# A change to a kernel

A Trainium2 kernel in raw Bass. Each change is traced through the code before it is run; then its result is given, and at the end why.

## The inputs

From the reference program:

~~~python
D_MODEL = 1024
BATCH = 1
SEQ = 512
DEPTH = 1
CHUNK = 128
RET_HEADS = 4
RET_DK = 128
RET_DV = 256
RET_QK_W = RET_HEADS * RET_DK
RET_V_W = RET_HEADS * RET_DV
SGU_GROUPS = 4
SGU_W = 1024
SGU_GW = SGU_W // SGU_GROUPS
D_FF = 2816
CONV_W = 3
ROPE_BASE = 10000.0
EPS = 1e-6
IN_SPLITS = (RET_QK_W, RET_QK_W, RET_V_W, RET_V_W, SGU_W, SGU_W, D_MODEL, D_MODEL)
IN_W = sum(IN_SPLITS)
HEAD_DIM = 64
A_HEADS = 8
A_KV_HEADS = 2
IDX_HEADS = 8
IDX_DIM = 64
TOPK_MAX = 256
B_HEADS = 8
B_KV_HEADS = 2
WINDOW = 128
Q_BLOCK = 128
D_FF_2 = 4 * D_MODEL
ROPE_THETA = 10000.0
RMS_EPS = 1e-6
LN_EPS = 1e-6
A_Q = A_HEADS * HEAD_DIM
A_KV = A_KV_HEADS * HEAD_DIM
IDX_Q = IDX_HEADS * IDX_DIM
B_Q = B_HEADS * HEAD_DIM
B_KV = B_KV_HEADS * HEAD_DIM
SPLIT_SIZES = (A_Q, A_KV, A_KV, IDX_Q, IDX_DIM, IDX_HEADS, B_Q, B_KV, B_KV, D_MODEL, D_MODEL)
D_IN = sum(SPLIT_SIZES)
_drawn_inputs = setup_inputs
def setup_inputs(seed=0):
    out = dict(first_inputs(seed))
    for name, value in second_inputs(seed + 1).items():
        if name != "x":
            out[name + "_2"] = value
    return out
def setup_inputs(seed=0):
    import zlib
    import numpy as np
    out = dict(_drawn_inputs(seed))
    spreads = {}
    factors = {'sgu_ln_b': 3.733,
     'b_spatial': 4.121,
     'conv_b': 3.042,
     'attn_norm_w_2': 8.0,
     'idx_k_norm_w_2': 8.0,
     'idx_k_norm_b_2': 8.0,
     'sinks_2': 41.012,
     'mlp_norm_w_2': 4.093,
     'final_norm_w_2': 8.05}
    for name, (base, spread) in spreads.items():
        noise = np.random.default_rng([zlib.crc32(name.encode()), seed]).standard_normal(out[name].shape)
        drawn = base * np.exp(spread * noise) if base else spread * noise
        out[name] = __import__('jax').numpy.asarray(drawn.astype(out[name].dtype))
    for name, factor in factors.items():
        out[name] = (out[name] * factor).astype(out[name].dtype)
    return out
~~~

## The kernel

This version passes the check below. Parts that the changes do not touch are left out, as marked.

~~~python
import concourse.bass as bass
from concourse import mybir
from contextlib import ExitStack
P = 128
D = 1024
S = 512
NT = S // P
KT = D // P
RET_H, RET_DK, RET_DV = 4, 128, 256
SGU_G = 4
FF = 2816
FB = FF // P
FF2 = 4096
HD = 64
HEADS, KV_HEADS = 8, 2
TOPK = min(256, S // 4)
EPS = 1e-6
# ... lines 18 to 33 left out
TILE = [0, 1, 2, 3, 3, 2, 1, 0]
# ... lines 35 to 43 left out
def attention_events():
    events = []
    for s in range(PAIRS + 7):
# ... lines 47 to 57 left out
        for n, at in enumerate(PARTS):
            if at == s:
                events.append(("part", n))
    return events
def has_ticket(kind, n):
    if kind == "part":
        return part_of(n)[2] == part_of(n)[3] - 1
    return kind != "values"
EVENTS = attention_events()
# ... lines 67 to 73 stand in the diff
           ("index1", 8), ("g_b_0", 1), ("index2", 8), ("g_b_1", 1), ("index3", 8), ("g_b_2", 1), ("b_T", 5),
           ("g_b_3", 5), ("a_q", 4), ("g_a", GA_IN), ("attention", len(TICKETED)), ("y_a", 8),
           ("out2", 8), ("h4", 8),
           ("up2_0", 16), ("down2_0", 8), ("up2_1", 16), ("down2_1", 8)]
UNITS = [("qkvg", 12), ("sv", 4), ("u", 4), ("a_ret", 4), ("y_ret", 4), ("a_sgu", 4), ("y_sgu", 4),
# ... lines 79 to 82 left out
    at, out = 0, {}
# ... lines 84 to 87 left out
T0, N_TICKETS = starts(TICKETS)
ROTATING, COLUMN_BANK, VALUES_BANK = 5, 5, 6
def banks():
    out, rotating = [], 0
    for t in range(N_TICKETS):
# ... lines 93 to 95 left out
        elif TICKETED[n][0] == "part":
            out.append(COLUMN_BANK)
        else:
            out.append(rotating % ROTATING)
            rotating += 1
    return out
# ... lines 102 to 108 stand in the diff
NEXT = {"out1": "up1", "down1": "kv_iq", "out2": "up2_0"}
def slot_tables():
    slot, free = {u: u % 2 for u in range(N_UNITS)}, {u: u for u in range(N_UNITS)}
    for phase, u in JOINT.items():
        slot[u], slot[u + 1] = (phase, 0), u % 2
        free[u], free[u + 1] = u - 1, u
        if phase in NEXT:
            slot[u + 2], slot[u + 3] = (u + 1) % 2, (phase, 1)
# ... lines 117 to 122 stand in the diff
    return T0["attention"] + TICKETED.index((kind, n))
def column_ticket(which, c):
    return event("part", next(n for n in range(len(PARTS)) if part_of(n)[:2] == (which, c) and has_ticket("part", n)))
B_KV = [T0["b_kv_0"], T0["b_kv_0"] + 1, T0["b_kv_1"], T0["b_kv_1"] + 1]
G_B = [T0["g_b_0"], T0["g_b_1"], T0["g_b_2"]] + [T0["g_b_3"] + n for n in range(5)]
G_A = [T0["g_a"] + c for c in range(GA_IN)] + [column_ticket(0, c) for c in range(GA_IN, KT)]
Y_B = [column_ticket(1, c) for c in range(KT)]
OTB_AT = 40
HI_AT = {1: U0["y_b"], GA_PARTS + 1: U0["y_b"] + 1, GA_PARTS + 9: U0["y_a"]}
def completion_order():
    order = list(range(N_TICKETS))
    for phase, h in (("out1", "h2"), ("down1", "h3"), ("out2", "h4")):
        o, h, k = T0[phase], T0[h], T0["kv_iq"]
        after = [o, o + 1, o + 2, o + 3, o + 4, h, h + 1, o + 5, o + 6, h + 2, h + 3, o + 7]
# ... lines 137 to 142 left out
class Count:
    def __init__(self, engine, sem):
        self.engine, self.sem, self.n = engine, sem, 0
    def up(self, instruction):
        instruction.then_inc(self.sem, 1)
        self.n += 1
    def wait(self):
        if self.n:
            self.engine.wait_ge(self.sem, self.n)
    def take(self, n=1):
        self.n += n
        self.engine.wait_ge(self.sem, self.n)
def two_blocks(nc: bass.Bass, a, out: bass.AP):
# ... lines 156 to 160 left out
    with ctx:
        BASE = (nc.sbuf_base + 31) // 32 * 32
        KB = 1024
        def at(name, shape, offset, dt=f32):
            return nc.alloc_sbuf_tensor_at(name, shape, dt, offset=int(BASE + offset))
        x = at("x", [P, NT, D], 0)
        hT_hi = at("hT_hi", [P, KT, S], 16 * KB, f32r)
        hT_lo = at("hT_lo", [P, KT, S], 32 * KB, f32r)
        h_added = at("h_added", [P, KT, S], 16 * KB)
        h_rows = at("h_rows", [P, KT, S], 32 * KB)
        raw = at("raw", [P, 2, UNIT], 48 * KB)
        w_hi = at("w_hi", [P, 2, UNIT], 64 * KB, f32r)
        w_lo = at("w_lo", [P, 2, UNIT], 80 * KB, f32r)
        gain = at("gain", [P, 2, D], 96 * KB)
        mask = at("mask", [P, NT, S], 96 * KB)
        small0 = 104 * KB
        ident = at("ident", [P, P], small0)
# ... lines 178 to 181 left out
        A = small0 + 3776 + 832
        eps = cells[:, 0:1]
        rms = cells[:, 160:168]
        rstd = cells[:, 168:176]
        sq = cells[:, 4:8]
# ... lines 187 to 196 left out
        silu_g = at("silu_g", [P, NT, D], A + 16 * KB)
        qk = at("qk", [P, 2, NT, S], A + 32 * KB)
# ... lines 199 to 203 left out
        decay = at("decay", [P, 3, STRIP], A + 80 * KB)
        o_stat = at("o_stat", [P, 88], A + int(92.5 * KB))
        sv_stat = at("sv_stat", [P, 72], A + 87 * KB)
        spatial_T = at("spatial_T", [P, SGU_G, P], A + int(90.5 * KB))
# ... lines 208 to 213 stand in the diff
        oT_hi = at("oT_hi", [P, KT, S], A, f32r)
        oT_lo = at("oT_lo", [P, KT, S], A + 16 * KB, f32r)
        yT_hi = at("yT_hi", [P, KT, S], A + 32 * KB, f32r)
# ... lines 217 to 265 left out
        out_rows = at("out_rows", [P, NT, D], A + 72 * KB)
# ... lines 267 to 274 left out
        ps = ctx.enter_context(nc.psum_tensor("ps", [P, 8, S], f32))
        def sem(name):
            return ctx.enter_context(nc.semaphore(name))
        x_loaded = [sem(f"x_loaded{t}") for t in range(NT)]
        tables_loaded = sem("tables_loaded")
        gains_loaded = sem("gains_loaded")
        raw_loaded = [sem(f"raw_loaded{s}") for s in range(2)]
# ... lines 282 to 288 stand in the diff
        dve_step = sem("dve_step")
        act_step = sem("act_step")
        eps_set = sem("eps_set")
# ... lines 292 to 298 left out
        ident_loaded = sem("ident_loaded")
# ... lines 300 to 305 left out
        qk_rotated = sem("qk_rotated")
# ... lines 307 to 333 left out
        out_made = sem("out_made")
        stored = sem("stored")
        def bank(t):
            return ps[:, BANK[t], :]
        def await_psum(engine, t, i=0):
            engine.wait_ge(psum_ready, i * 8 + (ORDER[t] + 1))
        def await_evacuated(engine, t, i=0):
            engine.wait_ge(evacuated[BANK[t]], i + (TURN[t] + 1))
        block = ctx.enter_context(nc.Block())
        @block.sync
        def _(sp):
            def load(u, src, k, i=0, per=0):
                if u >= 2 or per:
                    sp.wait_ge(unit_split, i * (2 * per) + 2 * (u - 1))
                if len(src.shape) == 4:
                    dst = raw[:, u % 2, :].rearrange("p (k h n) -> p k h n", k=k, h=2)
                    parts = [(dst[:, :, h, :], src[:, :, h, :]) for h in range(2)]
# ... lines 351 to 364 stand in the diff
                w = rows(name)
# ... lines 366 to 375 stand in the diff
                tables_loaded, 16)
            sp.dma_start(sink, a["sinks"][0, :].partition_broadcast(P)).then_inc(tables_loaded, 16)
            sp.dma_start(spatial[:, :, :], a["w_spatial"].rearrange("g p q -> p g q")).then_inc(tables_loaded, 16)
            sp.dma_start(conv_rows[:, 0:3, :], a["conv_w"].rearrange("t (j c) -> j t c", c=P)).then_inc(
                tables_loaded, 16)
            sp.dma_start(conv_rows[:, 3, :], a["conv_b"].rearrange("(j c) -> j c", c=P)).then_inc(tables_loaded, 16)
# ... lines 382 to 422 left out
            for phase, name in (("y_b", "w_branch_b"), ("y_a", "w_branch_a")):
                for j in range(2):
                    load(U0[phase] + j, rows(name)[:, :, j * 512:j * 512 + 512], 4)
            long("out2", "w_out2", 4)
            w_up2 = rows("w_up2")
            for half in range(2):
                with sp.Fori(0, 4) as i:
                    for j in range(2):
# ... lines 431 to 459 stand in the diff
                if u % 2:
                    split(u)
                    u += 1
                with pool.Fori(0, (end - u) // 2) as i:
                    for s in range(2):
                        split(u + s, i)
                if (end - u) % 2:
# ... lines 467 to 473 stand in the diff
                split(u)
            split_all(U0["up1"] + 2, JOINT["down1"])
            for u in range(JOINT["down1"], U0["kv_iq"]):
                split(u)
# ... lines 478 to 491 left out
        def _(pe):
            h_in = Count(pe, h_made)
            def claim(t, i=0):
                if TURN[t]:
                    pe.wait_ge(evacuated[BANK[t]], i + TURN[t])
            def three(dst, a_hi, a_lo, b_hi, b_lo, start, stop):
                first = nc.tensor.matmul(dst, a_hi, b_hi, start=start, stop=False)
                nc.tensor.matmul(dst, a_hi, b_lo, start=False, stop=False)
                return first, nc.tensor.matmul(dst, a_lo, b_hi, start=False, stop=stop)
            def weights(u, k, n, i=0, per=0, wait=True):
                if wait:
                    pe.wait_ge(unit_split, i * (2 * per) + 2 * (u + 1))
                pair = slot_of(u + per)
                return [w[:, 0:k * n].rearrange("p (k n) -> p k n", k=k) for w in pair]
            def first_two_T(u, t, phase):
                for half in range(2):
                    for tt in (2 * half, 2 * half + 1):
                        await_h(phase, tt)
                    tok = slice(half * S // 2, (half + 1) * S // 2)
                    for c in range(4):
                        hi, lo = weights(u + c // 2, KT, 256, wait=half == 0 and c % 2 == 0)
# ... lines 513 to 516 left out
                        cc = slice(c % 2 * P, (c % 2 + 1) * P)
                        for kk in range(KT):
                            first, last = three(ps[:, BANK[t + c], tok], hi[:, kk, cc], lo[:, kk, cc],
                                                hT_hi[:, kk, tok], hT_lo[:, kk, tok], kk == 0, kk == KT - 1)
                            if half == 0 and c % 2 == 0 and kk == 0:
                                first.then_inc(unit_started, 1)
                        if half == 1:
                            last.then_inc(psum_ready, 1)
            def column(u, t, k, n, c, r_hi, r_lo, i=0, per=0, ready=None):
                hi, lo = weights(u, k, n, i, per, wait=c == 0)
                claim(t, i)
                for kk in range(k):
                    if ready:
                        ready(kk)
                    cc = slice(c * P, (c + 1) * P)
                    first, last = three(bank(t), hi[:, kk, cc], lo[:, kk, cc], r_hi[:, kk, :],
                                        r_lo[:, kk, :], kk == 0, kk == k - 1)
                    if c == 0 and kk == 0:
                        first.then_inc(unit_started, 1)
                last.then_inc(psum_ready, 1)
# ... lines 537 to 552 stand in the diff
                        claim(t + tt, i)
                    tok = slice(tt * P, (tt + 1) * P)
                    for kk in range(k):
                        first, last = three(ps[:, BANK[t + tt], 0:n], hT_hi[:, k0 + kk, tok],
                                            hT_lo[:, k0 + kk, tok], hi[:, kk, :], lo[:, kk, :],
                                            start and kk == 0, stop and kk == k - 1)
                        if tt == 0 and kk == 0:
                            first.then_inc(unit_started, 1)
                    if stop:
                        last.then_inc(psum_ready, 1)
            def unit_L(u, t, k0, l_hi, l_lo, start, stop, ready):
                hi, lo = weights(u, 2, D)
                for kk in range(2):
                    ready(k0 + kk)
                for tt in range(NT):
                    tok = slice(tt * P, (tt + 1) * P)
                    for half in range(2):
                        if start:
                            claim(t + 2 * tt + half)
                        for kk in range(2):
                            cc = slice(half * 512, half * 512 + 512)
                            first, last = three(bank(t + 2 * tt + half), l_hi[:, k0 + kk, tok],
                                                l_lo[:, k0 + kk, tok], hi[:, kk, cc], lo[:, kk, cc],
                                                start and kk == 0, stop and kk == 1)
                            if tt == 0 and half == 0 and kk == 0:
                                first.then_inc(unit_started, 1)
                        if stop:
                            last.then_inc(psum_ready, 1)
            def last_two_L(u, t, k0, l_hi, l_lo, ready, phase):
                both = [weights(u + j, 2, D, wait=j == 1) for j in range(2)]
                for kk in range(4):
                    ready(k0 + kk)
                for tt in range(NT):
                    tok = slice(tt * P, (tt + 1) * P)
                    for half in range(2):
                        cc = slice(half * 512, half * 512 + 512)
                        for kk in range(4):
                            hi, lo = both[kk // 2]
                            first, last = three(bank(t + 2 * tt + half), l_hi[:, k0 + kk, tok], l_lo[:, k0 + kk, tok],
                                                hi[:, kk % 2, cc], lo[:, kk % 2, cc], False, kk == 3)
                            if tt == 0 and half == 0 and kk % 2 == 0:
                                first.then_inc(unit_started, 1)
                        last.then_inc(psum_ready, 1)
# ... lines 596 to 605 left out
            def transposes(t, blocks, width=P):
                claim(t)
                for n, src in enumerate(blocks):
                    k = src.shape[0]
                    last = nc.tensor.transpose(ps[:, BANK[t], n * width:n * width + width], src, ident[0:k, 0:k])
                last.then_inc(psum_ready, 1)
            def h_transposes(phase, tt):
                h_in.take()
# ... lines 614 to 649 stand in the diff
            held = {}
            for kind, h in RETENTION:
                if kind == "scores":
                    for mb in range(NT):
                        claim(t)
                        nc.tensor.matmul(bank(t), kT[:, h, mb * P:(mb + 1) * P], qT[:, h, :],
# ... lines 656 to 658 left out
                else:
                    for mb in range(NT):
                        await_evacuated(pe, held[h, mb])
                    for pair in range(2):
                        claim(t)
                        for nn in range(2):
                            n0 = (2 * pair + nn) * P
                            for mb in range(NT):
                                last = nc.tensor.matmul(ps[:, BANK[t], nn * 256:nn * 256 + 256],
# ... lines 668 to 670 left out
                        last.then_inc(psum_ready, 1)
# ... lines 672 to 682 left out
            for c in range(KT):
                t = T0["mix"] + c
                claim(t)
                for n in range(NT):
                    last = nc.tensor.matmul(ps[:, BANK[t], n * P:(n + 1) * P], sv[:, n, c * P:(c + 1) * P],
                                            spatial_T[:, c // 2, :], start=True, stop=True)
                last.then_inc(psum_ready, 1)
            narrow("a_ret", hT_hi, hT_lo)
            for tt in range(NT):
                await_h("o_T", tt)
# ... lines 693 to 695 left out
            long("out1", 4, mT_hi, mT_lo, ready=lambda k: pe.wait_ge(lo_made, KT + k + 1), after="h2")
# ... lines 697 to 705 left out
            long("down1", FB // 2, f_hi, f_lo, ready=lambda k: pe.wait_ge(f_made, k + 1),
                 after="h3")
            def head_pairs(src, tt, t):
                transposes(t, [src[:, tt, r * P:(r + 1) * P] for r in range(4)])
            def await_tickets(base, n):
                for t in range(base, base + n):
                    await_evacuated(pe, t)
# ... lines 713 to 763 left out
            def column_part(n):
# ... lines 765 to 775 left out
                for kk in range(k * part // parts, k * (part + 1) // parts):
                    first, last = three(bank(t), hi[:, kk, col], lo[:, kk, col], r_hi[:, kk, :], r_lo[:, kk, :],
                                        kk == 0, kk == k - 1)
                    if cc == 0 and kk == 0:
                        first.then_inc(unit_started, 1)
                if part == parts - 1:
                    last.then_inc(psum_ready, 1)
# ... lines 783 to 787 left out
            for kind, s in EVENTS:
# ... lines 789 to 806 left out
                k0 = 0 if branch else max(tt - 1, 0)
                nk = tt + 1 - k0
                if kind == "logits":
                    t = event("logits", s)
                    q, k = (qT_a, kT_a) if branch else (qT_b, kT_b)
                    if branch and s == NT * HEADS:
                        for n in range(5):
                            await_evacuated(pe, event("a_T", n))
                    claim(t)
                    nc.tensor.matmul(ps[:, BANK[t], 0:nk * P], q[:, h % 4, tt * P:(tt + 1) * P],
                                     k[:, h // 4, k0 * P:(tt + 1) * P], start=True, stop=True).then_inc(psum_ready, 1)
# ... lines 818 to 820 left out
                else:
                    value = dsa_value if branch else swa_value
                    b = VALUES_BANK + turn % 2
                    if h == 0 and turn < 2:
                        await_evacuated(pe, max(t for t in range(T0["attention"]) if BANK[t] == b))
                    elif h == 0:
                        pe.wait_ge(o2_made, turn - 1)
                    await_evacuated(pe, event("probs_T", s))
                    for n in range(nk):
                        last = nc.tensor.matmul(ps[:, b, h * HD:(h + 1) * HD], probs_T[:, s % 2, n * P:(n + 1) * P],
                                                value(k0 + n, h // 4), start=n == 0, stop=n == nk - 1)
                    last.then_inc(values_made, 1)
            for turn in range(NT, 2 * NT):
                await_evacuated(pe, event("out_T", turn))
            for j in range(2):
                unit_T(U0["y_a"] + j, T0["y_a"] + 4 * j, 4, 512, oTa_hi, oTa_lo)
            long("out2", 4, m2_hi, m2_lo, ready=lambda k: pe.wait_ge(lo_made, 2 * KT + NT + k + 1), after="h4")
            for half in range(2):
                t, u = T0[f"up2_{half}"], U0[f"up2_{half}"]
                if half == 0:
                    first_two_T(u, t, "h4")
                for j in range(2 if half == 0 else 0, 8):
# ... lines 843 to 849 stand in the diff
            return FIRST_STEPS if kind == "none" else STEPS
        @block.scalar
        def _(act):
            step = Count(act, act_step)
            rms_out = Count(act, rms_made)
            x_added_in = Count(act, x_added)
            hi_out = Count(act, hi_made)
            hot_in = Count(act, hot)
            def evacuate(t, dst, func, src=None):
                await_psum(act, t)
# ... lines 860 to 866 stand in the diff
            def load_gain(n, src):
                act.dma_start(gain[:, n, :], src.partition_broadcast(P)).then_inc(gains_loaded, 16)
            def boundary(kind, tin, tout):
                step.up(nc.scalar.activation(sq[:, 1:2], eps, ACT.Sqrt))
                for which, tt in steps(kind):
                    tok = slice(tt * P, (tt + 1) * P)
                    rms_out.wait()
                    if which == "A" and kind == "norm":
                        b = BANK[tin + 2 * tt]
                        await_psum(act, tin + 2 * tt + 1)
                        step.up(nc.scalar.activation(h_added[:, :, tok],
                                                     ps[:, b:b + 2, :].rearrange("p b (k n) -> p (b k) n", k=4),
                                                     ACT.Square, accum_out=sq[:, 0:1]))
# ... lines 880 to 885 stand in the diff
                        elif kind == "plain":
                            for half in range(2):
                                await_evacuated(act, tin + 2 * tt + half)
                        else:
                            x_added_in.take()
                        squares = out_rows[:, tt, :] if tout is None else h_rows[:, :, tok]
                        row = x[:, tt, :] if tout is None else x[:, tt, :].rearrange("p (k n) -> p k n", k=KT)
                        step.up(nc.scalar.activation(squares, row, ACT.Square, accum_out=sq[:, 3:4]))
# ... lines 894 to 901 stand in the diff
                            await_psum(act, t)
# ... lines 903 to 908 stand in the diff
                     ps[:, BANK[T0["conv_cols"]], 0:8 * FB].rearrange("p (t j) -> p t j", t=4))
            evacuate(T0["spatial_T"], spatial_T[:, :, :], ACT.Copy,
                     bank(T0["spatial_T"]).rearrange("p (g q) -> p g q", g=SGU_G))
# ... lines 912 to 918 left out
            await_evacuated(act, T0["h1"] + 7)
            load_gain(0, a["sgu_ln_g"])
            load_gain(1, a["sgu_ln_b"])
# ... lines 922 to 935 stand in the diff
                    t += NT
                    continue
                if h + 2 < RET_H:
                    decay_exp(h + 2)
                for pair in range(2):
                    evacuate(t, o[:, 2 * pair:2 * pair + 2, h, :], ACT.Copy,
                             bank(t).rearrange("p (n e) -> p n e", n=2))
                    t += 1
            act.wait_ge(o_stats, NT * RET_H)
            nc.scalar.activation(o_stat[:, 60:76], o_stat[:, 13:45:2], ACT.Sqrt, bias=eps).then_inc(o_rms, 1)
# ... lines 946 to 948 left out
            await_evacuated(act, T0["ret"] + 19)
            act.dma_start(spatial_b[:, :, :].rearrange("p g q -> p (g q)"),
                          a["b_spatial"].rearrange("g q -> (g q)").partition_broadcast(P)).then_inc(
                              spatial_b_loaded, 16)
            act.wait_ge(sv_stats, NT)
            nc.scalar.activation(sv_stat[:, 64:68], sv_stat[:, 49:57:2], ACT.Sqrt, bias=eps).then_inc(sv_rms, 1)
# ... lines 955 to 981 left out
            await_evacuated(act, T0["h2"] + 7)
            load_gain(0, a["g_post_ffn"])
            load_gain(1, a["attn_norm"])
            def up_unit(j, i=0):
# ... lines 986 to 988 left out
                for c in range(2):
                    await_psum(act, t + c, i)
                    col = i * 4 + (j + c * FB)
                    nc.scalar.activation(taps[:, j % 2, c, :], bank(t + c), ACT.Identity,
                                         bias=conv[:, 3, bass.ds(col, 1)],
                                         scale=conv[:, 1, bass.ds(col, 1)]).then_inc(centre, 1)
                if j or not isinstance(i, int):
                    give_hi(U0["up1"] + j + 2, i, 4)
                await_evacuated(act, t, i)
# ... lines 998 to 1087 left out
            for kind, s in EVENTS:
                if kind == "logits":
# ... lines 1090 to 1094 left out
                    nc.scalar.activation(probs[:, s % 4, 0:nk * P], probs[:, s % 4, 0:nk * P], ACT.Exp,
                                         bias=nm[:, turn % 2, h:h + 1], scale=-1.0,
                                         accum_out=rs[:, turn % 2, h:h + 1]).then_inc(probs_made, 1)
# ... lines 1098 to 1111 left out
                elif kind == "out_T":
                    t = event("out_T", s)
                    view = bank(t).rearrange("p (k n) -> p k n", k=4)
                    tok = slice(TILE[s] * P, (TILE[s] + 1) * P)
# ... lines 1116 to 1126 left out
                elif kind == "part":
                    which, c, part, parts = part_of(s)
# ... lines 1129 to 1134 left out
            await_evacuated(act, event("logits", PAIRS - 1))
# ... lines 1136 to 1149 left out
            for half in range(2):
                for i in range(2):
                    for j in range(8):
                        t = T0[f"up2_{half}"] + j
                        await_evacuated(act, t, i)
                        nc.scalar.activation(f2_t[:, j % 4, :], f2_t[:, j % 4, :], ACT.Square).then_inc(squared, 1)
                        act.wait_ge(squared, i * 8 + (16 * half + j + 1))
                        nc.scalar.activation(f2_hi[:, bass.ds(i * 8 + j, 1), :], f2_t[:, j % 4:j % 4 + 1, :],
                                             ACT.Copy).then_inc(f2_hi_made, 1)
                        u = U0[f"up2_{half}"] + 4 * i + j // 2 + 2
                        if j % 2 and u != U0["up2_0"] + 2:
                            give_hi(u)
                after = U0["up2_1"] if half == 0 else N_UNITS
# ... lines 1163 to 1168 stand in the diff
            rms_in = Count(dve, rms_made)
            h_out = Count(dve, h_made)
            hi_in = Count(dve, hi_made)
            hot_out = Count(dve, hot)
            lo_out = Count(dve, lo_made)
            V = nc.vector
            def boundary(kind, tin, tout, post, pre):
                for which, tt in steps(kind):
                    c = 2 * tt + (which == "B")
                    tok = slice(tt * P, (tt + 1) * P)
                    if which == "A" and kind == "norm":
# ... lines 1180 to 1182 left out
                        for half in range(2):
                            t = tin + 2 * tt + half
                            V.scalar_tensor_tensor(h_added[:, 4 * half:4 * half + 4, tok],
# ... lines 1186 to 1188 left out
                                                   ALU.mult, ALU.mult).then_inc(evacuated[BANK[t]], 1)
                        for half in range(2):
                            await_evacuated(dve, tin + 2 * tt + half)
                        row = x[:, tt, :].rearrange("p (k n) -> p k n", k=KT)
                        V.tensor_tensor(row, row, h_added[:, :, tok], ALU.add).then_inc(x_added, 1)
                    elif which == "A" and kind == "plain":
                        for half in range(2):
                            t = tin + 2 * tt + half
# ... lines 1197 to 1202 stand in the diff
                            dve.wait_ge(x_loaded[tt], 16)
                        elif kind == "plain":
                            for half in range(2):
                                await_evacuated(dve, tin + 2 * tt + half)
                        step.up(V.reciprocal(rstd[:, c:c + 1], rms[:, c:c + 1]))
                        step.wait()
                        if tout is None:
                            V.scalar_tensor_tensor(out_rows[:, tt, :], x[:, tt, :], rstd[:, c:c + 1], gain[:, pre, :],
# ... lines 1211 to 1222 stand in the diff
                            dst = (slice(None), slice(4 * half, 4 * half + 4), slice(tt * P, (tt + 1) * P))
                            hi_in.take()
                            V.tensor_tensor(hT_lo[dst], bank(t).rearrange("p (k n) -> p k n", k=4),
                                            hT_hi[dst].bitcast(f32), ALU.subtract).then_inc(evacuated[BANK[t]], 1)
            def low(u, n=UNIT):
                hi, lo = slot_of(u)
                dve.wait_ge(hi_given, hi_count(u))
# ... lines 1230 to 1237 stand in the diff
            step.up(V.tensor_scalar(nsink, sink, -1.0, None, ALU.mult))
            step.wait()
            V.tensor_tensor(gm[1], gm[0], lg, ALU.min).then_inc(gamma_arg, 1)
            dve.wait_ge(gamma_exp, 1)
            step.up(V.tensor_scalar(gm[3], gm[2], 2.0, None, ALU.add))
# ... lines 1243 to 1263 left out
            def rope(src, dst, heads, half, table, tt, tmp, tile_of, count):
# ... lines 1265 to 1273 left out
                last = V.tensor_tensor(tb, t4[:, :, ::-1, :], s, ALU.mult)
                if tile_of is None:
                    step.up(last)
                else:
                    last.then_inc(evacuated[BANK[tile_of]], 1)
                    await_evacuated(dve, tile_of)
# ... lines 1280 to 1286 left out
            def decay_args(h):
# ... lines 1288 to 1292 left out
                V.tensor_tensor(decay[:, h % 2, :], decay[:, h % 2, :], decay[:, 2, :], ALU.add).then_inc(decay_arg, 1)
# ... lines 1294 to 1654 left out
~~~

## The check

Each version is built for the chip and then run in the instruction-level simulator with its race detector on. The run must end, and the outputs must be finite and agree with the reference within bounds. A version can fail by a data race, a semaphore race, a deadlock, NaN or inf, wrong values, a read of memory that it has not written, or a refusal by the build. The simulator fills memory that was never written with NaN and refuses most reads of bytes that still belong to an earlier tile.

## Change 1, to the kernel above

~~~diff
--- before.py
+++ after.py
@@ -67,7 +67,7 @@
 TICKETED = [e for e in EVENTS if has_ticket(*e)]
 RETENTION = [("scores", 0), ("scores", 1), ("values", 0), ("scores", 2), ("values", 1),
              ("scores", 3), ("values", 2), ("values", 3)]
-TICKETS = [("h1", 8), ("conv_cols", 1), ("spatial_T", 1), ("qkvg", 24), ("qk_T", 8), ("ret", 24), ("sv", 8),
+TICKETS = [("h1", 8), ("conv_cols", 1), ("spatial_T", 1), ("qkvg", 20), ("qk_T", 8), ("g_end", 4), ("ret", 24), ("sv", 8),
            ("u", 8), ("o_T", 8), ("mix", 8), ("a_ret", 8), ("y_ret", 8), ("a_sgu", 8), ("y_sgu", 8),
            ("out1", 8), ("h2", 8), ("up1", 2 * FB), ("down1", 8), ("h3", 8),
            ("kv_iq", 4), ("iq_ik", 4), ("b_q", 4), ("b_kv_0", 2), ("i_T", 5), ("b_kv_1", 2),
@@ -102,7 +102,6 @@
 BANK = banks()
 TURN = [BANK[:t].count(BANK[t]) for t in range(N_TICKETS)]
 U0, N_UNITS = starts(UNITS)
-WARM = 12
 UNIT = 2048
 GIVEN = [0, *range(U0["out1"], N_UNITS)]
 JOINT = {phase: U0[phase] + n - 2 for phase, n in (("out1", 4), ("down1", FB // 2), ("out2", 4), ("down2_1", 8))}
@@ -117,6 +116,8 @@
             free[u + 2], free[u + 3], free[u + 4] = u + 1, u + 1, u + 3
     return slot, free
 SLOT, FREE = slot_tables()
+def raw_count(u):
+    return 32 * (u // 2 + u % 2)
 def hi_count(u):
     return sum((v in GIVEN) == (u in GIVEN) for v in range(u + 1))
 def event(kind, n):
@@ -208,6 +209,7 @@
         spatial = at("spatial", [P, SGU_G, P], A)
         conv_rows = at("conv_rows", [2 * FB, 4, P], A + 2 * KB)
         sv = at("sv", [P, NT, D], A + 48 * KB)
+        idle = at("idle", [P, P + S], A + 48 * KB, f32r)
         uT = at("uT", [P, KT, S], A + 64 * KB)
         spatial_b = at("spatial_b", [P, SGU_G, P], A + 80 * KB)
         mix_t = at("mix_t", [P, 2, S], A + 82 * KB)
@@ -282,7 +284,13 @@
         unit_hi = sem("unit_hi")
         hi_given = sem("hi_given")
         unit_split = sem("unit_split")
-        first_low = sem("first_low")
+        first_loaded = [sem(f"first_loaded{h}") for h in range(2)]
+        first_hi = sem("first_hi")
+        idle_set = sem("idle_set")
+        ones_set = sem("ones_set")
+        gain_made = sem("gain_made")
+        tail_squares = sem("tail_squares")
+        tail_bias = sem("tail_bias")
         unit_started = sem("unit_started")
         psum_ready = sem("psum_ready")
         evacuated = [sem(f"evacuated{b}") for b in range(8)]
@@ -351,14 +359,12 @@
                 else:
                     dst = raw[:, u % 2, 0:k * src.shape[2]].rearrange("p (k n) -> p k n", k=k)
                     parts = [(dst[:, h:h + k // 2, :], src[:, h:h + k // 2, :]) for h in (0, k // 2)]
-                for part, of in parts:
-                    sp.dma_start(part, of).then_inc(raw_loaded[u % 2], 16)
+                for h, (part, of) in enumerate(parts):
+                    sp.dma_start(part, of).then_inc(raw_loaded[u % 2] if u or per else first_loaded[h], 16)
             def load_x(t):
                 sp.dma_start(x[:, t, :], a["x"][0, t * P:(t + 1) * P, :]).then_inc(x_loaded[t], 16)
             load_x(0)
-            sp.dma_start(gain[:, 0, :], a["g_pre_mix"].partition_broadcast(P)).then_inc(gains_loaded, 16)
             load_x(1)
-            sp.dma_start(ident[:, :], a["ident"]).then_inc(ident_loaded, 16)
             def rows(name):
                 return a[name].rearrange("(k p) n -> p k n", p=P)
             def wide(name, c, n=512):
@@ -366,10 +372,11 @@
                 return [w[:, h * 4:h * 4 + 4, c:c + n] for h in range(2)]
             w1 = rows("w_in")
             u = U0["qkvg"]
-            for h, src in enumerate(wide("w_in", 0)):
-                load(u + h, src, 4)
-                for t in ((2,), (3,))[h]:
-                    load_x(t)
+            first, second = wide("w_in", 0)
+            load(u, first, 4)
+            load_x(2)
+            load_x(3)
+            load(u + 1, second, 4)
             for src, dst in ((a["rope1"], rope1), (a["distance"], distance), (a["rope2"], rope2), (a["band"], band)):
                 sp.dma_start(dst[:], src).then_inc(tables_loaded, 16)
             sp.dma_start(lg, a["ret_decay_logit"].rearrange("a h -> (a h)").partition_broadcast(P)).then_inc(
@@ -431,29 +438,29 @@
                         load(U0[f"up2_{half}"] + j,
                              w_up2[:, :, bass.ds(i * 512 + (half * 2048 + j * 256), 256)], KT, i, 2)
                 long(f"down2_{half}", "w_down2", 8, 16 * half)
-            for t in range(NT):
+            for t in range(NT - 1):
                 sp.wait_ge(out_made, t + 1)
                 sp.dma_start(out[0, t * P:(t + 1) * P, :], out_rows[:, t, :]).then_inc(stored, 16)
-            sp.wait_ge(stored, 16 * NT)
+            sp.wait_ge(out_made, NT)
+            sp.dma_start(out[0, S - P:S, 0:D // 2], out_rows[:, NT - 1, 0:D // 2]).then_inc(stored, 16)
+            sp.wait_ge(stored, 16 * (NT + 1))
         @block.gpsimd
         def _(pool):
-            def split(u, i=0, first=False, n=UNIT):
+            def split(u, i=0, n=UNIT):
                 s = u % 2
                 hi, lo = slot_of(u)
                 given = u in GIVEN
                 if not given:
-                    pool.wait_ge(raw_loaded[s], i * 32 + 32 * (u // 2 + 1))
+                    pool.wait_ge(raw_loaded[s], i * 32 + raw_count(u))
                     if u >= 2:
                         pool.wait_ge(unit_started, i * 2 + FREE[u])
                     nc.gpsimd.tensor_tensor(hi[:, 0:n], raw[:, s, 0:n], zero.broadcast_to([P, n]),
                                             ALU.add).then_inc(unit_hi, 1)
                 pool.wait_ge(hi_given if given else unit_hi, i * 2 + hi_count(u))
+                if u == 1:
+                    pool.wait_ge(unit_split, 2)
                 for half in range(2):
                     c = slice(half * n // 2, (half + 1) * n // 2)
-                    if first:
-                        c = slice((2 + half) * n // 4, (3 + half) * n // 4)
-                    if first and half == 1:
-                        pool.wait_ge(first_low, 1)
                     nc.gpsimd.tensor_tensor(lo[:, c], raw[:, s, c], hi[:, c].bitcast(f32),
                                             ALU.subtract).then_inc(unit_split, 1)
             def split_all(u, end):
@@ -467,7 +474,6 @@
                     split(end - 1)
             nc.gpsimd.memset(zero, 0.0).then_inc(zero_set, 1)
             pool.wait_ge(zero_set, 1)
-            split(0, first=True)
             split(1)
             split_all(2, U0["out1"])
             for u in range(U0["out1"], U0["up1"]):
@@ -537,16 +543,27 @@
             def unit_T(u, t, k, n, r_hi, r_lo, i=0, per=0, ready=None):
                 for c in range(n // P):
                     column(u, t + c, k, n, c, r_hi, r_lo, i, per, None if c else ready)
-            def unit_N(u, t, k, n, k0, start, stop, i=0, per=0, after=None, tiles=range(NT)):
+            def first_unit(t):
+                h_transposes("h1", 0)
+                h_transposes("h1", 1)
+                warm(T0["h1"] + 4, 6)
+                hi, lo = weights(0, 4, 512, wait=False)
+                for tt in range(NT):
+                    await_h("h1", tt)
+                    claim(t + tt)
+                    tok = slice(tt * P, (tt + 1) * P)
+                    for kk in range(4):
+                        if tt == 0 and kk % 2 == 0:
+                            pe.wait_ge(unit_split, 1 + kk // 2)
+                        first, last = three(bank(t + tt), hT_hi[:, kk, tok], hT_lo[:, kk, tok], hi[:, kk, :],
+                                            lo[:, kk, :], kk == 0, False)
+                        if tt == 0 and kk == 0:
+                            first.then_inc(unit_started, 1)
+                        if tt == 1 and kk % 2:
+                            h_transposes("h1", 2 + kk // 2)
+                table_transposes()
+            def unit_N(u, t, k, n, k0, start, stop, i=0, per=0, tiles=range(NT)):
                 for tt in tiles:
-                    if after:
-                        for next_ in ((0, 1), (2,), (3,), ())[tt]:
-                            h_transposes(after, next_)
-                            if after == "h1" and next_ == NT - 1:
-                                table_transposes()
-                            if next_ == (1 if after == "h1" else 0):
-                                keep_warm(T0[after] + 2 * next_ + 2, WARM)
-                        await_h(after, tt)
                     if tt == tiles[0]:
                         hi, lo = weights(u, k, n, i, per, wait=tt == 0)
                     if start:
@@ -614,36 +631,42 @@
                 for half in range(2):
                     transposes(T0[phase] + 2 * tt + half,
                                [h_rows[:, 4 * half + n, tt * P:(tt + 1) * P] for n in range(4)])
-            def keep_warm(t, n):
-                claim(t)
+            def warm(t, n):
                 for _ in range(n):
-                    nc.tensor.transpose(bank(t)[:, 0:P], ident[:, :], ident[:, :])
+                    nc.tensor.matmul(bank(t), idle[:, 0:P], idle[:, P:P + S], start=True, stop=True)
             def await_h(phase, tt):
                 for half in range(2):
                     await_evacuated(pe, T0[phase] + 2 * tt + half)
             def narrow(phase, r_hi, r_lo, ready=None):
                 for j in range(4):
                     unit_T(U0[phase] + j, T0[phase] + 2 * j, KT, 256, r_hi, r_lo, ready=ready if j == 0 else None)
-            def wide(phase, n=512, after=None):
+            def wide(phase, n=512):
                 for h in range(2):
-                    unit_N(U0[phase] + h, T0[phase], 4, n, 4 * h, h == 0, h == 1, after=None if h else after)
+                    unit_N(U0[phase] + h, T0[phase], 4, n, 4 * h, h == 0, h == 1)
             def table_transposes():
                 pe.wait_ge(tables_loaded, 16 * 9)
                 transposes(T0["conv_cols"], [conv_rows[:, n, :] for n in range(4)], 2 * FB)
                 transposes(T0["spatial_T"], [spatial[:, g, :] for g in range(SGU_G)])
+            pe.wait_ge(idle_set, 1)
+            warm(T0["h1"] + 5, 10)
+            pe.wait_ge(gains_loaded, 16)
+            pe.wait_ge(ones_set, 1)
+            for half in range(2):
+                nc.tensor.matmul(ps[:, 6 + half, :], gain[0:1, 1, 0:P], gain[0:1, 0, half * S:half * S + S],
+                                 start=True, stop=True).then_inc(gain_made, 1)
+            warm(T0["h1"] + 5, 6)
             pe.wait_ge(ident_loaded, 16)
-            for b in range(2):
+            first_unit(T0["qkvg"])
+            unit_N(U0["qkvg"] + 1, T0["qkvg"], 4, 512, 4, False, True)
+            for n in range(1, 6):
+                if n == 5:
+                    for tt in range(NT):
+                        for w in range(2):
+                            pe.wait_ge(qk_rotated, 4 * w + tt + 1)
+                            transposes(T0["qk_T"] + 2 * tt + w, [qk[:, w, tt, h * P:(h + 1) * P] for h in range(RET_H)])
                 for h in range(2):
-                    unit_N(U0["qkvg"] + 2 * b + h, T0["qkvg"] + 4 * b, 4, 512, 4 * h, h == 0, h == 1,
-                           after=None if b or h else "h1")
-            with pe.Fori(1, 3) as i:
-                for b in range(2):
-                    for h in range(2):
-                        unit_N(U0["qkvg"] + 2 * b + h, T0["qkvg"] + 4 * b, 4, 512, 4 * h, h == 0, h == 1, i, 4)
-            for tt in range(NT):
-                for w in range(2):
-                    pe.wait_ge(qk_rotated, 4 * w + tt + 1)
-                    transposes(T0["qk_T"] + 2 * tt + w, [qk[:, w, tt, h * P:(h + 1) * P] for h in range(RET_H)])
+                    unit_N(U0["qkvg"] + 2 * n + h, T0["qkvg"] + 4 * n if n < 5 else T0["g_end"], 4, 512, 4 * h,
+                           h == 0, h == 1)
             for t in range(T0["qk_T"], T0["qk_T"] + 8):
                 await_evacuated(pe, t)
             t = T0["ret"]
@@ -843,7 +866,8 @@
                     unit_T(u + j, t + 2 * j, KT, 256, hT_hi, hT_lo)
                 long(f"down2_{half}", 8, f2_hi, f2_lo,
                      ready=lambda k, half=half: pe.wait_ge(f2_made, 16 * half + k + 1))
-        FIRST_STEPS = [("B", 0), ("B", 1), ("C", 0), ("C", 1), ("B", 2), ("B", 3), ("C", 2), ("C", 3)]
+        FIRST_STEPS = [("B", 0), ("B", 1), ("W", 0), ("C", 0), ("W", 1), ("C", 1), ("B", 2), ("B", 3), ("C", 2),
+                       ("C", 3)]
         STEPS = [("A", 0), ("B", 0), ("A", 1), ("C", 0), ("B", 1), ("A", 2), ("C", 1), ("B", 2),
                  ("A", 3), ("C", 2), ("B", 3), ("C", 3)]
         def steps(kind):
@@ -860,7 +884,7 @@
                 nc.scalar.activation(dst, bank(t) if src is None else src, func).then_inc(evacuated[BANK[t]], 1)
             def give_hi(u, i=0, per=0, started=False, n=UNIT):
                 s = u % 2
-                act.wait_ge(raw_loaded[s], i * (16 * per) + 32 * (u // 2 + 1))
+                act.wait_ge(raw_loaded[s], i * (16 * per) + raw_count(u))
                 if started:
                     act.wait_ge(unit_started, FREE[u])
                 nc.scalar.activation(slot_of(u)[0][:, 0:n], raw[:, s, 0:n], ACT.Copy).then_inc(hi_given, 1)
@@ -880,6 +904,22 @@
                         step.wait()
                         rms_out.up(nc.scalar.activation(rms[:, 2 * tt:2 * tt + 1], sq[:, 0:1], ACT.Sqrt,
                                                         bias=eps, scale=1.0 / D))
+                    elif which == "W":
+                        half = slice(tt * UNIT // 2, (tt + 1) * UNIT // 2)
+                        act.wait_ge(first_loaded[tt], 16)
+                        nc.scalar.activation(w_hi[:, 0, half], raw[:, 0, half], ACT.Copy).then_inc(
+                            hi_given if tt else first_hi, 1)
+                    elif which == "B" and tout is None and tt == NT - 1:
+                        for half in range(2):
+                            cc = slice(half * D // 2, (half + 1) * D // 2)
+                            await_evacuated(act, tin + 2 * tt + half)
+                            nc.scalar.activation(h_rows[:, 4 * half:4 * half + 4, tok],
+                                                 x[:, tt, cc].rearrange("p (k n) -> p k n", k=4), ACT.Square,
+                                                 accum_out=sq[:, 3 * half:3 * half + 1]).then_inc(tail_squares, 1)
+                        act.wait_ge(tail_squares, 2)
+                        act.wait_ge(tail_bias, 1)
+                        rms_out.up(nc.scalar.activation(rms[:, 2 * tt + 1:2 * tt + 2], sq[:, 3:4], ACT.Sqrt,
+                                                        bias=sq[:, 2:3], scale=1.0 / D))
                     elif which == "B":
                         if kind == "none":
                             act.wait_ge(x_loaded[tt], 16)
@@ -894,8 +934,6 @@
                         step.wait()
                         rms_out.up(nc.scalar.activation(rms[:, 2 * tt + 1:2 * tt + 2], sq[:, 3:4], ACT.Sqrt,
                                                         bias=eps, scale=1.0 / D))
-                        if kind == "none" and tt == 1:
-                            give_hi(0)
                     elif which == "C" and tout is not None:
                         for half in range(2):
                             t = tout + 2 * tt + half
@@ -903,6 +941,8 @@
                             hi_out.up(nc.scalar.activation(
                                 hT_hi[:, 4 * half:4 * half + 4, tt * P:(tt + 1) * P],
                                 bank(t).rearrange("p (k n) -> p k n", k=4), ACT.Copy))
+            act.dma_start(gain[0:1, 0, :], a["g_pre_mix"][None, :]).then_inc(gains_loaded, 16)
+            act.dma_start(ident[:, :], a["ident"]).then_inc(ident_loaded, 16)
             act.wait_ge(eps_set, 1)
             boundary("none", None, T0["h1"])
             evacuate(T0["conv_cols"], conv[:, :, :], ACT.Copy,
@@ -922,14 +962,15 @@
             for b in range(2):
                 for tt in range(NT):
                     evacuate(T0["qkvg"] + 8 + 4 * b + tt, v[:, tt, b * 512:b * 512 + 512], ACT.Copy)
-            for b in range(2):
-                for tt in range(NT):
-                    evacuate(T0["qkvg"] + 16 + 4 * b + tt, silu_g[:, tt, b * 512:b * 512 + 512], ACT.Silu)
+            for tt in range(NT):
+                evacuate(T0["qkvg"] + 16 + tt, silu_g[:, tt, 0:512], ACT.Silu)
             for tt in range(NT):
                 for w, dst in ((0, qT), (1, kT)):
                     t = T0["qk_T"] + 2 * tt + w
                     evacuate(t, dst[:, :, tt * P:(tt + 1) * P], ACT.Copy,
                              bank(t).rearrange("p (h n) -> p h n", h=RET_H))
+            for tt in range(NT):
+                evacuate(T0["g_end"] + tt, silu_g[:, tt, 512:1024], ACT.Silu)
             t = T0["ret"]
             for kind, h in RETENTION:
                 if kind == "scores":
@@ -1163,6 +1204,8 @@
                 for u in range(U0[f"down2_{half}"] + 2, min(after + 2, N_UNITS)):
                     give_hi(u, started=True)
             boundary("plain", T0["down2_1"], None)
+            act.wait_ge(out_made, NT + 1)
+            act.dma_start(out[0, S - P:S, D // 2:D], out_rows[:, NT - 1, D // 2:D]).then_inc(stored, 16)
         @block.vector
         def _(dve):
             step = Count(dve, dve_step)
@@ -1197,6 +1240,24 @@
                             cc = slice(half * 512, half * 512 + 512)
                             await_psum(dve, t)
                             V.tensor_tensor(x[:, tt, cc], bank(t), x[:, tt, cc], ALU.add).then_inc(evacuated[BANK[t]], 1)
+                            if tout is None and tt == NT - 1:
+                                await_evacuated(dve, t)
+                                step.up(V.tensor_tensor(out_rows[:, tt, cc], x[:, tt, cc], gain[:, pre, cc], ALU.mult))
+                    elif which == "W":
+                        dve.wait_ge(hi_given if tt else first_hi, 1)
+                        half = slice(tt * UNIT // 2, (tt + 1) * UNIT // 2)
+                        V.tensor_tensor(w_lo[:, 0, half], raw[:, 0, half], w_hi[:, 0, half].bitcast(f32),
+                                        ALU.subtract).then_inc(unit_split, 1)
+                    elif which == "B" and tout is None and tt == NT - 1:
+                        dve.wait_ge(tail_squares, 1)
+                        V.tensor_scalar(sq[:, 2:3], sq[:, 0:1], 1.0 / D, EPS, ALU.mult, ALU.add).then_inc(tail_bias, 1)
+                        rms_in.take()
+                        step.up(V.reciprocal(rstd[:, c:c + 1], rms[:, c:c + 1]))
+                        step.wait()
+                        for half in range(2):
+                            cc = slice(half * 512, half * 512 + 512)
+                            V.tensor_scalar(out_rows[:, tt, cc], out_rows[:, tt, cc], rstd[:, c:c + 1], None,
+                                            ALU.mult).then_inc(out_made, 1)
                     elif which == "B":
                         rms_in.take()
                         if kind == "none":
@@ -1211,12 +1272,10 @@
                                                    ALU.mult, ALU.mult).then_inc(out_made, 1)
                         else:
                             row, g = [r.rearrange("p (k n) -> p k n", k=KT) for r in (x[:, tt, :], gain[:, pre, :])]
+                            if kind == "none":
+                                g = ps[:, 6:8, :].rearrange("p b (k n) -> p (b k) n", k=4)
                             h_out.up(V.scalar_tensor_tensor(h_rows[:, :, tok], row, rstd[:, c:c + 1], g,
                                                             ALU.mult, ALU.mult))
-                        if kind == "none" and tt == 1:
-                            dve.wait_ge(hi_given, 1)
-                            V.tensor_tensor(w_lo[:, 0, 0:UNIT // 2], raw[:, 0, 0:UNIT // 2],
-                                            w_hi[:, 0, 0:UNIT // 2].bitcast(f32), ALU.subtract).then_inc(first_low, 1)
                     elif which == "C" and tout is not None:
                         for half in range(2):
                             t = tout + 2 * tt + half
@@ -1230,8 +1289,10 @@
                 for c in (slice(0, n // 2), slice(n // 2, n)):
                     V.tensor_tensor(lo[:, c], raw[:, u % 2, c], hi[:, c].bitcast(f32),
                                     ALU.subtract).then_inc(unit_split, 1)
+            V.memset(idle[:, :].bitcast(f32), 0.0).then_inc(idle_set, 1)
             V.memset(eps, EPS).then_inc(eps_set, 1)
-            dve.wait_ge(gains_loaded, 16)
+            V.memset(gain[0:1, 1, 0:P], 1.0).then_inc(ones_set, 1)
+            dve.wait_ge(gain_made, 2)
             boundary("none", None, T0["h1"], None, 0)
             dve.wait_ge(tables_loaded, 16 * 9)
             step.up(V.tensor_scalar(gm[0], lg, -1.0, None, ALU.mult))
~~~

### Trace

1. The hunks in order.
 - TICKETS: `qkvg` 24 becomes 20, and `g_end` 4 is added after `qk_T`.
 - WARM is removed. `raw_count` is added.
 - `idle` is a [P, 640] f32r buffer at A+48 KB, the offset of `sv`.
 - `first_low` is removed and eight semaphores are added.
 - SP: unit 0 signals `first_loaded[h]`; the gain and ident loads leave SP; tile 3 is stored in halves.
 - Pool: unit 0 is no longer split there, and unit 1 waits for `unit_split` 2.
 - PE: `first_unit`, `warm`, a gain broadcast into banks 6 and 7, and the Fori unrolled.
 - ACT and DVE: "W" steps, a new order for silu and qk_T, and a split tail for output tile 3.

2. Ticket numbering. h1 is 0..7, conv_cols 8, spatial_T 9, qkvg 10..29, qk_T 30..37, g_end 38..41, ret 42. Before, qkvg was 10..33, qk_T 34..41 and ret 42, so later bases do not move. PE issues n=1..4, then at n=5 the eight qk_T transposes, then g_end, which matches the ticket order that `psum_ready` counts. ACT evacuates 18..29, then qk_T, then `T0["g_end"] + tt`, in that order too. The assignment lines in `banks()` are partly left out; the literal banks 6 and 7 fit t % 8 at the start.

3. Can qk_T deadlock against ACT? Under that mapping ticket 34 claims bank 2 after ticket 26 (`qkvg`+16), which ACT evacuates before it waits for any qk_T ticket. Ticket 38 claims bank 6 after ticket 30, evacuated by ACT before g_end. Of the qkvg tickets, `qk_rotated` depends on 0..7 only. This closes.

4. Raw counts. Unit 0 puts nothing on `raw_loaded[0]`. `raw_count(2)` = 32, `raw_count(4)` = 64, `raw_count(1)` = 32, `raw_count(3)` = 64. Each matches the loads of its slot. A looped load whose base is u=0 has `per` nonzero, so `if u or per` sends it to `raw_loaded`. Both printed waiters, `split` and `give_hi`, use the new function.

5. Unit 0 split. The SP parts are k-rows 0:2 and 2:4, that is columns 0:1024 and 1024:2048. W0 waits `first_loaded[0]`, writes `w_hi[:, 0, half]` and raises `first_hi`; W1 raises `hi_given`. `hi_count` of unit 0 is 1, so later given units still count right. DVE waits for each and raises `unit_split` to 1 and then 2. PE waits 1 before kk=0 and 2 before kk=2, where columns 1024 onward start.

6. Could Pool supply one of those counts? Pool computes unit 1's hi, raises only `unit_hi`, then meets `pool.wait_ge(unit_split, 2)` before its two increments. Values 1 and 2 can only be DVE's. SP's unit 2 load waits for `unit_split` 2, after both readers of raw slot 0. Unit 1 on PE waits for 4. Unit 2's hi waits for `unit_started` 2, raised by unit 1's first matmul. The Trainium skill's tensor engine page says matmuls start and complete in program order, so unit 0's reads are over. No semaphore race here.

7. First-phase progress. PE transposes tiles 0 and 1 after `h_made` 1 and 2, then warms bank 4. ACT and DVE run B0, B1, W0, C0, W1, C1, B2, B3, C2, C3. PE at tt=0 needs C0, W0 and W1. At tt=1 it needs C1; after kk=1 and kk=3 it transposes tiles 2 and 3, which need B2 and B3, both before C2. At tt=2 and tt=3 it needs C2 and C3, whose transposes are issued. No cycle. Accumulating banks 2..5 are claimed after the h1 tickets there are evacuated, and table transposes use banks 0 and 1. Interleaved transposes are in other banks than the open group, so no `has_written` clearing reaches it.

8. Gain broadcast. `gain[0:1, 0, :]` is loaded by ACT's DMA and waited through `gains_loaded` 16; the ones come from DVE's memset, waited through `ones_set`. K=1, M=128, N=512 writes all partitions of one bank per matmul. DVE waits `gain_made` 2. Its `scalar_tensor_tensor` takes x from SBUF and g from PSUM, one PSUM tensor input, as the PSUM page requires. The view `ps[:, 6:8, :]` gives [P, 8, 128], the shape of row.

9. Are banks 6 and 7 overwritten before the last gain read? Tile 3's transposes write them after `h_in.take()` reaches 4, raised by that last read. Concurrent PE work before then sits in banks 0..5. The later `load_gain` follows h1+7's evacuation, so it follows PE's read of the SBUF row, and its `gains_loaded` increments come after the first.

10. Warm matmuls. `idle` is set in full, 640 words, through the same address bitcast to f32, and `idle_set` gates them. Bank 5 and later bank 4 are rewritten by tile 2's transposes with PE order alone. `sv` is written far later. Other occupants of A+48 KB are in left-out lines, the tables' addresses among them. Whether the build demands an f32r-typed producer for this operand is not stated by the Trainium skill; the zeros themselves are exact.

11. Tail on DVE and ACT. In A3, each half does x += bank, raises `evacuated`, waits for it, then writes `out_rows = x * gain`. Gain was already used by B0. ACT squares half 0 into `sq[:, 0:1]` and half 1 into `sq[:, 3:4]`, since the index is 3*half. Tile 2's Sqrt read of `sq[:, 3:4]` is finished by `rms_out.wait()` at the loop head. DVE waits `tail_squares` 1, which ACT's first activation alone gives first, and forms sq0/D + EPS. ACT then takes Sqrt(sq3/D + bias), the right total with eps counted once. It waits both `tail_squares` 2 and `tail_bias` 1.

12. Counts at the tail. One `rms_made` increment meets one take. `step.wait()` covers both `out_rows` products and the reciprocal before the in-place scaling. `out_made` reaches 3 after three tiles, then 4 and 5. SP stores half 0 at 4, ACT stores half 1 at 5 = NT + 1. `stored` totals 3*16 + 16 + 16 = 80 = 16*(NT+1). The DRAM halves are disjoint.

13. Moved scratch: squares go to `h_rows` for tile 3, and `out_rows` tile 3 is written while PE may still be on the second half of tile 3. Does PE read either? The down2_1 left operand is f2, and hT's last reader is up2_1, finished before any down2_1 ticket. The joint slot's address and f2's are left out, so an overlap cannot be shown.

14. Removed names: `after`, `keep_warm`, `WARM`, `first`, `first_low`. All printed callers were changed; callers in left-out lines cannot be checked. The unrolled PE blocks keep the same 12 unit waits, `2 * (u + 1)`.

15. Weighing. Every printed chain closes. The riskiest new access is the gain in banks 6 and 7, closed by `h_in.take()` before tile 3's transposes and `gain_made` before the first read. Remaining risks are hidden addresses at A+48 KB and the joint slot, and the f32r idle operand at build. A pass is forecast.

Verdict before the run: it passes the check (chance of passing: 78 in 100).

### Result

The version passed the check.

## Why change 1 passed

A near version failed with a semaphore race:

~~~text
SemaphoreRace: Pool (I-684) increments semaphore 110:unit_split from 2 to 3 and is not ordered after SP (I-168)'s wait for it >= 2, which can be met by DVE (I-10009) (incremented it to 1), DVE (I-10015) (incremented it to 2) and also by DVE (I-10009) (incremented it to 1) and this update: on hardware the wait may pass after either.
~~~

From that version to this one:

~~~diff
--- before.py
+++ after.py
@@ -361,5 +361,5 @@
                     parts = [(dst[:, h:h + k // 2, :], src[:, h:h + k // 2, :]) for h in (0, k // 2)]
                 for h, (part, of) in enumerate(parts):
-                    sp.dma_start(part, of).then_inc(raw_loaded[u % 2] if u else first_loaded[h], 16)
+                    sp.dma_start(part, of).then_inc(raw_loaded[u % 2] if u or per else first_loaded[h], 16)
             def load_x(t):
                 sp.dma_start(x[:, t, :], a["x"][0, t * P:(t + 1) * P, :]).then_inc(x_loaded[t], 16)
@@ -458,4 +458,6 @@
                                             ALU.add).then_inc(unit_hi, 1)
                 pool.wait_ge(hi_given if given else unit_hi, i * 2 + hi_count(u))
+                if u == 1:
+                    pool.wait_ge(unit_split, 2)
                 for half in range(2):
                     c = slice(half * n // 2, (half + 1) * n // 2)
~~~

The place that could most easily break is the shared count `unit_split`. DVE's two "W" steps raise it to 1 and 2 for unit 0. SP's unit 2 load waits for 2*(2-1) = 2 before refilling raw slot 0, and PE waits for 2 before kk=2. Pool also raises the same semaphore for unit 1, and its work needs nothing from DVE's "W" steps.

The added `if u == 1: pool.wait_ge(unit_split, 2)` keeps Pool's first increment behind both of DVE's, so only DVE can supply values 1 and 2.

The near version lacks those two lines. Its message names the pair: SP (I-168)'s wait for >= 2 could be met by DVE (I-10009) and DVE (I-10015), or by DVE (I-10009) and Pool (I-684). In the second case SP could overwrite columns 1024:2048 of raw slot 0 while W1 still needs them, and PE could read an unfinished `w_lo`. That damage was not run.

The deciding rule comes from the message: a wait must not be reachable by alternative increments. In the kernel before the change, Pool ran `split(0, first=True)` and then `split(1)`. One in-order engine made all these increments, and its last for unit 0 waited for DVE's `first_low`.

On a chip. No chip run of this version is shown, and a pass in the simulator leaves that open.

The trace in hindsight. The forecast was right. Step 6 decided it: it asked whether Pool could supply a count and closed that with the right line. Step 14 is false: "keep the same 12 unit waits, `2 * (u + 1)`". The unrolled loop holds 10, unit 1 one more, and unit 0 has its own waits for 1 and 2. Step 7 leaves out that tt=0 also needs C1: under step 2's mapping ticket 10 shares bank 2 with h1 ticket 2. C1 comes before B2, so no cycle arises. Steps 2, 3, 10 and 13 rested on left-out lines: bank assignment, `qk_rotated`, other occupants at A+48 KB, the joint slot. The result settles for the checker that the `idle` operand builds and that no race or wrong value follows from those addresses.

To carry over. When part of a split moves to another engine but still raises the same counting semaphore, check for each low threshold whether the other engine's increments can arrive early and stand in for the intended ones.
